# A change to a kernel

A Trainium2 kernel in Tile. Each change is traced through the code before it is run; then its result is given, and at the end why.

## The inputs

From the reference program:

~~~python
D_MODEL = 1024
BATCH = 1
SEQ = 1024
DEPTH = 2
N_A = DEPTH // 2
N_B = DEPTH - N_A
HEAD_DIM = 64
N_MIX_HEADS = 12
N_KV_GROUPS = 2
HEADS_PER_GROUP = N_MIX_HEADS // N_KV_GROUPS
N_MEM_HEADS = 4
N_MEM = 256
L_CMP = 32
CMP_STRIDE = 16
CMP_HIDDEN = 256
L_SEL = 64
TOP_N = 16
WINDOW = 512
Q_BLOCK = 128
D_FF = 2816
CONV_WIDTH = 3
ROPE_THETA = 10000.0
EPS = 1e-6
NEG = -1e30
FORCE_BONUS = 1e4
MIX_W = N_MIX_HEADS * HEAD_DIM
MEM_W = N_MEM_HEADS * HEAD_DIM
BRANCH_KV_W = 6 * N_KV_GROUPS * HEAD_DIM
GATE_W = 3 * N_MIX_HEADS
A_IN = MIX_W + BRANCH_KV_W + GATE_W + MEM_W
B_IN = MIX_W + MEM_W
SHARED_W = 2 * MIX_W + N_MIX_HEADS
kernel_name = "yoco_nsa_fox_hybrid"
_drawn_inputs = setup_inputs
def setup_inputs(seed: int = 0) -> dict:
    key = jax.random.key(seed)
    ks = jax.random.split(key, 24)
    f32 = jnp.float32
    nrm = lambda k, shape, scale: jax.random.normal(k, shape, f32) * scale
    return {
        "x": nrm(ks[0], (BATCH, SEQ, D_MODEL), 1.0),
        "mem": nrm(ks[1], (BATCH, N_MEM, D_MODEL), 1.0),
        "attn_norm": 1.0 + nrm(ks[2], (DEPTH, D_MODEL), 0.02),
        "ffn_norm": 1.0 + nrm(ks[3], (DEPTH, D_MODEL), 0.02),
        "mem_norm": 1.0 + nrm(ks[4], (DEPTH, D_MODEL), 0.02),
        "w_mem_kv": nrm(ks[5], (DEPTH, D_MODEL, 2 * MEM_W), D_MODEL ** -0.5),
        "w_o": nrm(ks[6], (DEPTH, MIX_W + MEM_W, D_MODEL), (MIX_W + MEM_W) ** -0.5),
        "w_up": nrm(ks[7], (DEPTH, D_MODEL, 2 * D_FF), D_MODEL ** -0.5),
        "conv_w": nrm(ks[8], (DEPTH, CONV_WIDTH, 2 * D_FF), CONV_WIDTH ** -0.5),
        "conv_b": nrm(ks[9], (DEPTH, 2 * D_FF), 0.01),
        "w_down": nrm(ks[10], (DEPTH, D_FF, D_MODEL), D_FF ** -0.5),
        "a_w_in": nrm(ks[11], (N_A, D_MODEL, A_IN), D_MODEL ** -0.5),
        "a_gate_b": nrm(ks[12], (N_A, GATE_W), 0.01),
        "a_cmp_pos": nrm(ks[13], (N_A, 2, L_CMP, HEAD_DIM), 0.1),
        "a_cmp_w1": nrm(ks[14], (N_A, 2, L_CMP * HEAD_DIM, CMP_HIDDEN), (L_CMP * HEAD_DIM) ** -0.5),
        "a_cmp_b1": nrm(ks[15], (N_A, 2, CMP_HIDDEN), 0.01),
        "a_cmp_w2": nrm(ks[16], (N_A, 2, CMP_HIDDEN, HEAD_DIM), CMP_HIDDEN ** -0.5),
        "a_cmp_b2": nrm(ks[17], (N_A, 2, HEAD_DIM), 0.01),
        "b_w_in": nrm(ks[18], (N_B, D_MODEL, B_IN), D_MODEL ** -0.5),
        "kv_norm": 1.0 + nrm(ks[19], (D_MODEL,), 0.02),
        "w_kv_shared": nrm(ks[20], (D_MODEL, SHARED_W), D_MODEL ** -0.5),
        "b_fgate": 3.0 + nrm(ks[21], (N_MIX_HEADS,), 0.1),
        "final_norm": 1.0 + nrm(ks[22], (D_MODEL,), 0.02),
    }
def setup_inputs(seed=0):
    import zlib
    import numpy as np
    out = dict(_drawn_inputs(seed))
    spreads = {}
    factors = {'attn_norm': 8.0,
     'ffn_norm': 2.77,
     'mem_norm': 8.0,
     'conv_b': 5.411,
     'a_gate_b': 8.0,
     'a_cmp_b1': 8.0,
     'a_cmp_b2': 8.0,
     'kv_norm': 8.0,
     'b_fgate': 7.574,
     'final_norm': 2.82}
    for name, (base, spread) in spreads.items():
        noise = np.random.default_rng([zlib.crc32(name.encode()), seed]).standard_normal(out[name].shape)
        drawn = base * np.exp(spread * noise) if base else spread * noise
        out[name] = __import__('jax').numpy.asarray(drawn.astype(out[name].dtype))
    for name, factor in factors.items():
        out[name] = (out[name] * factor).astype(out[name].dtype)
    return out
~~~

## The kernel

This version passes the check below. Parts that the changes do not touch are left out, as marked.

~~~python
import heapq
import math
from contextlib import ExitStack
import concourse.bass as bass
import concourse.tile as tile
from concourse import mybir
from concourse._compat import with_exitstack
F32 = mybir.dt.float32
F32R = mybir.dt.float32r
BF16 = mybir.dt.bfloat16
AF = mybir.ActivationFunctionType
ALU = mybir.AluOpType
# ... lines 13 to 15 left out
P = 128
D = 1024
S = 1024
NT = S // P
KT = D // P
CH = 512
NH = 12
NG = 2
NMH = 4
HD = 64
NMEM = 256
# ... lines 27 to 31 left out
C_ID, C_RV, C_NH, C_CAU, C_WIN, C_CMP, C_TRI, C_ONE = 0, 128, 129, 130, 258, 386, 898, 1026
C_W = 1154
def f32(ap):
    return ap.bitcast(F32)
class Plan:
    OVERLAP = {"ACT": 0.14, "DVE": 0.06}
    def __init__(self, **free):
        self.free, self.tasks, self.held = free, [], {}
    def add(self, eng, us, fn, deps=(), prio=0.0, acq=(), rel=()):
        t = {"eng": eng, "us": us, "fn": fn, "prio": prio, "acq": acq, "rel": rel, "id": len(self.tasks), "out": []}
        deps = {d["id"]: (d, w) for d, w in (d if isinstance(d, tuple) else (d, 0.1) for d in deps if d is not None)}
        t["wait"] = len(deps)
        for d, w in deps.values():
            d["out"].append((t, w))
        self.tasks.append(t)
        return t
    def can(self, t):
        free, held = self.free, self.held
# ... lines 50 to 63 left out
    def run(self):
        engines = ("SP", "POOL", "DVE", "ACT", "PE")
# ... lines 66 to 72 left out
        while True:
            for e in engines:
                skipped, q = [], ready[e]
                while q and not busy[e]:
# ... lines 77 to 83 left out
                    busy[e] = e != "SP"
# ... lines 85 to 105 left out
class Trunk:
    def __init__(self, ctx, tc, a, out):
        self.tc, self.nc, self.a, self.out = tc, tc.nc, a, out
        e = ctx.enter_context
        self.cp = e(tc.tile_pool(name="cp", bufs=1))
        self.wp = e(tc.tile_pool(name="wp", bufs=1))
        self.hp = e(tc.tile_pool(name="hp", bufs=1))
        self.pp = e(tc.tile_pool(name="pp", bufs=1, space=PSUM))
        self.dp = e(tc.tile_pool(name="dp", bufs=1, space=DRAM))
        self.uid = 0
    def nm(self, s):
        self.uid += 1
        return f"{s}_{self.uid}"
    def psa(self):
        return self.pp.tile([P, 2 * CH], F32, tag="psa", name=self.nm("psa"), bufs=2)
    def psb(self):
        return self.pp.tile([P, CH], F32, tag="psb", name=self.nm("psb"), bufs=4)
    def sb(self, pool, shape, dtype, tag, bufs):
        return pool.tile(shape, dtype, tag=tag, name=self.nm(tag), bufs=bufs)
    def wraw(self, shape):
        return self.sb(self.wp, shape, F32, "wr", 3)
    def whl(self, shape):
        return self.sb(self.wp, shape, F32R, "wh", 4), self.sb(self.wp, shape, F32R, "wl", 4)
    def hpair(self):
        return (self.sb(self.hp, [P, KT, CH], F32R, "hT", 4), self.sb(self.hp, [P, KT, CH], F32R, "hT", 4))
    def split(self, src, hi, lo, scale=None, low=None):
        nc = self.nc
        if scale is None:
            nc.scalar.activation(hi, src, AF.Copy)
            (low or nc.vector).tensor_tensor(lo, src, f32(hi), ALU.subtract)
        else:
            nc.scalar.activation(hi, src, AF.Copy, scale=scale)
            nc.vector.scalar_tensor_tensor(lo, src, scale, f32(hi), ALU.mult, ALU.subtract)
    def constants(self):
        nc, cp, a = self.nc, self.cp, self.a
        c = cp.tile([P, C_CAU], F32, name="consts")
        nc.sync.dma_start(c, a["consts"][:, 0:C_CAU])
        self.ident = c[:, C_ID:C_ID + P]
        self.rv = c[:, C_RV:C_RV + 1]
        self.m_cau = cp.tile([P, S], BF16, name="caub")
# ... lines 146 to 152 stand in the diff
        nc.vector.memset(self.m_win[:, P:4 * P], 0.0)
        nc.vector.tensor_copy(self.m_win[:, 0:P], m[:, P:2 * P])
        nc.vector.tensor_copy(self.m_win[:, 4 * P:], m[:, 0:P])
        self.m_cmp = keep.tile([P, NT, 64], BF16, name="cmpb")
        nc.vector.tensor_copy(self.m_cmp, m[:, 2 * P:].rearrange("p (t n) -> p t n", t=NT))
    def gain(self, pool, row, bufs=1):
        g = self.sb(pool, [P, D], F32, "gb", bufs)
        self.nc.sync.dma_start(g, row.to_broadcast([P, D]))
        return g
    def rstd(self, pool, x, junk):
        nc = self.nc
        ss = self.sb(pool, [P, 2], F32, "ss", 4)
        nc.scalar.activation(junk, x, AF.Square, accum_out=ss[:, 0:1])
        nc.vector.tensor_scalar(ss[:, 1:2], ss[:, 0:1], 1.0 / D, EPS, ALU.mult, ALU.add)
        r = self.sb(pool, [P, 1], F32, "rs", 4)
        nc.gpsimd.tensor_tensor(r, ss[:, 1:2], self.nhalf, ALU.pow)
        return r
    def norm_t(self, pool, x, gb, hi, lo, o):
        self.norm_turn(self.norm_x(pool, x, gb), hi, lo, o)
    def norm_x(self, pool, x, gb):
        nc = self.nc
        xn = self.sb(pool, [P, D], F32, "xn", 2)
        r = self.rstd(pool, x, xn)
        if gb is None:
            nc.vector.tensor_scalar(xn, x, r, None, ALU.mult)
        else:
            nc.vector.scalar_tensor_tensor(xn, x, r, gb, ALU.mult, ALU.mult)
        return xn
    def norm_turn(self, xn, hi, lo, o, wide=False):
        nc = self.nc
        if wide:
            pt = self.psa().rearrange("p (k t) -> p k t", k=KT)
            for kt in range(KT):
                nc.tensor.transpose(pt[:, kt, :], xn[:, kt * P:(kt + 1) * P], self.ident)
            self.split(pt, hi[:, :, o:o + P], lo[:, :, o:o + P])
            return
        for b in range(2):
            pt = self.psb().rearrange("p (k t) -> p k t", k=4)
            for k in range(4):
                kt = b * 4 + k
                nc.tensor.transpose(pt[:, k, :], xn[:, kt * P:(kt + 1) * P], self.ident)
# ... lines 194 to 207 left out
        for kt in range(KT):
            self.mm3(ps, wcol(kt), (h[c][0][:, kt, :], h[c][1][:, kt, :]), kt == 0, kt == KT - 1)
            if kt % 2:
                yield
    def load_cols(self, w, c0, width=P):
        raw = self.wraw([P, KT, width])
        self.nc.sync.dma_start(raw, w[:, c0:c0 + width].rearrange("(k p) n -> p k n", p=P))
        hi, lo = self.whl([P, KT, width])
        self.split(raw, hi, lo)
        return lambda kt: (hi[:, kt, :], lo[:, kt, :])
    def load_rows(self, w, k0, nk, cols, gcol=None, pool=None):
        width = sum(n for _, n in cols)
        raw = self.wraw([P, nk, width])
        o = 0
        for c0, n in cols:
            self.nc.sync.dma_start(raw[:, :, o:o + n], w[k0 * P:(k0 + nk) * P, c0:c0 + n].rearrange("(k p) n -> p k n", p=P))
            o += n
        if pool is None:
            hi, lo = self.whl([P, nk, width])
        else:
            hi, lo = (self.sb(pool, [P, nk, width], F32R, n, KT // nk) for n in ("bh", "bl"))
        if gcol is None:
            self.split(raw, hi, lo)
        else:
            for k in range(nk):
                g = gcol[:, k0 + k:k0 + k + 1]
                self.nc.scalar.activation(hi[:, k, :], raw[:, k, :], AF.Identity, scale=g)
                self.nc.vector.scalar_tensor_tensor(lo[:, k, :], raw[:, k, :], g, f32(hi[:, k, :]), ALU.mult, ALU.subtract)
        return hi, lo
    def load_block(self, w, cols, gcol=None, step=2, pool=None):
        tiles = [self.load_rows(w, k0, min(step, KT - k0), cols, gcol, pool) for k0 in range(0, KT, step)]
        def at(kt, c0, n):
            hi, lo = tiles[kt // step]
            return hi[:, kt % step, c0:c0 + n], lo[:, kt % step, c0:c0 + n]
# ... lines 242 to 248 stand in the diff
            xl = self.sb(pool, [P, D], F32, "xl", 2)
            nc.sync.dma_start(xl, a["mem"][0, t * P:(t + 1) * P, :])
            self.norm_t(pool, xl, gb, mh, ml, t * P)
            yield
        kd = self.dp.tile([2, NMH * HD, NMEM], F32, name=f"kmem{l}")
        vd = self.dp.tile([NMEM, NMH, 2 * HD], F32, name=f"vmem{l}")
        self.mem.append((kd, vd))
        k, v = self.psa(), self.psa()
        for k0 in range(0, KT, 2):
            hi, lo = self.load_rows(a["w_mem_kv"][l], k0, 2, [(0, 512)])
            for m in range(2):
                ms, ks = slice(m * P, (m + 1) * P), slice(m * CH, m * CH + NMEM)
                for i in range(2):
                    kt = k0 + i
                    first, last = kt == 0, kt == KT - 1
                    self.mm3(k[:, ks], (hi[:, i, ms], lo[:, i, ms]), (mh[:, kt, :], ml[:, kt, :]), first, last)
                    self.mm3(v[:, ks], (mh[:, kt, ms], ml[:, kt, ms]), (hi[:, i, NMEM:], lo[:, i, NMEM:]), first, last)
            yield
        for m in range(2):
            st = self.sb(pool, [P, 2, NMEM], F32R, "st", 2)
            self.split(k[:, m * CH:m * CH + NMEM], st[:, 0, :], st[:, 1, :])
            for i in range(2):
                nc.sync.dma_start(kd[i, m * P:(m + 1) * P, :], f32(st[:, i, :]))
            self.store_v(pool, v[:, m * CH:m * CH + NMEM], vd[m * P:(m + 1) * P], NMH)
    def store_v(self, pool, ps, dst, nh):
        st = self.sb(pool, [P, nh, 2, HD], F32R, "sv", 2)
        v = ps.rearrange("p (h d) -> p h d", d=HD)
        self.split(v, st[:, :, 0, :], st[:, :, 1, :])
        self.nc.sync.dma_start(dst, f32(st).rearrange("p h s d -> p h (s d)"))
    @staticmethod
    def groups(br):
        out, cur, off = [], [], 0
        def fit(off, n):
            if "joint" not in br:
# ... lines 283 to 382 left out
    def normalise(self, br, ii):
# ... lines 384 to 386 left out
        if ii is None:
# ... lines 388 to 390 left out
            nc.gpsimd.tensor_tensor(p, p, r.rearrange("p (i o) -> p i o", o=1).to_broadcast(list(p.shape)), ALU.mult)
# ... lines 392 to 442 left out
    def pace(steps, items):
# ... lines 444 to 451 left out
        for it, w in reversed(list(zip(items, size))):
# ... lines 453 to 456 left out
    def attention(self, ap, l, od, units, work, spare, lead=4, lag=2, lead_work=2):
        units = list(units)
# ... lines 459 to 539 left out
            if st and k < n_fill:
                owed += max(total, 0) / (n_fill - k)
                while owed >= 1 and work:
                    owed -= 1
                    advance()
            if 0 <= k - lag < len(steps):
                for part in range(len(steps[k - lag]["t"])):
                    self.value(steps[k - lag], part)
                if steps[k - lag]["end"]:
                    finish(k, steps[k - lag]["u"])
            if not work and whole and k % 4 == 0:
                operand()
            if k == units[-1]["start"]:
                w_o = self.load_block(self.a["w_o"][l], [(0, CH)])
        while whole:
            operand()
        assert not work and not later
        return oT, w_o
    @staticmethod
    def columns(n):
        return max(0.11, 0.004 + 0.435e-3 * n)
    def planned(self, ap, l, od, units, works, spare, lead):
        pl, steps, users, oT, done = Plan(psa=2, psb=4, pt=self.n_pt, wr=3), [], {}, [], {}
        for u in units:
            u["start"] = len(steps)
            u["steps"] = self.value_steps(u)
            for st in u["steps"]:
                st["k"] = len(steps)
                steps.append(st)
        n_fill, total, count = units[-spare]["start"], sum(w["n"] for w in works), 0
        loaded, last_pe = [], [None, None]
        for w in works:
            prio = [(count + i) * n_fill / total for i in range(w["n"])]
            count += w["n"]
# ... lines 574 to 580 stand in the diff
            brs = u["branches"]
            scored = brs if len(brs) == 1 else brs[0:2]
            for br in brs:
                tag, _, bufs = br["p"]
                same = users.setdefault(tag, [])
                br["before"] = same[-bufs] if len(same) >= bufs else None
                same.append(br)
            deps = [(done[n], 6.0) for n in u["needs"]] + [start]
            deps += [s_last[k - 2] if k > 1 else None, w_last[k - 3] if k > 2 else None, *(n_last[k - 4] if k > 3 else ())]
            deps += [x for i in u.get("takes", ()) for x in (s_last[i], w_last[i])]
            ld = pl.add("SP", 0.0, u["load"], deps, 0.0)
            ready = {}
            for i, br in enumerate(scored):
                due = min(st["k"] for st in u["steps"] if any(q[0] is br for q in st["ps"]))
                prio, joint, es = due - lead, br.get("joint"), []
                gs = self.groups(br)
                for j, g in enumerate(gs):
                    it = {"u": u, "br": br, "grp": g, "first": j == 0, "load": i == 0 and j == 0}
                    s_us = e_us = m_us = 0.0
                    for ii, o, n in g:
                        if joint:
                            segs = ([n - 192] if n > 192 else []) + [192]
                        else:
                            cuts = [o] + [b for b in (CH,) if o < b < o + n] + [o + n]
                            segs = [b - a for a, b in zip(cuts, cuts[1:])]
                        w = n - 64 if joint else n
                        s_us += 2 * sum(map(self.columns, segs))
                        m_us += 0.15 + 1.04e-3 * w + (0.22 if joint else 0)
                        e_us += 0.49 + 0.82e-3 * w + (0.33 if joint else 0)
                    if len(g) == 4 and self.even(br):
                        m_us = 0.15 + 1.04e-3 * sum(n for _, _, n in g)
                    s = pl.add("PE", s_us, lambda it=it: self.score(it), [s_prev, (ld, 4.0)], prio, ["psa"])
                    old = [r for b in (br, joint) if b and b["before"] for r in reads[id(b["before"])]]
                    kept = br["spans"][0][2] is None
# ... lines 615 to 622 left out
                for b in brs[i:i1]:
                    eng = "POOL" if b["on"] == "pool" else "DVE"
                    if eng == "POOL" and self.even(b):
                        n = 4 * (b["spans"][0][1] - b["spans"][0][0])
                        t = pl.add(eng, 0.4 + 1.65e-3 * n, lambda b=b: self.normalise(b, None), [sm], prio + 1)
                        ready.update({(id(b), ii): t for ii in range(4)})
# ... lines 629 to 633 left out
            n_last.append(list({t["id"]: t for t in ready.values()}.values()))
# ... lines 635 to 658 left out
        def both(load, mid, hi, lo, deps, prio):
            t = pl.add("SP", 0.0, load, deps, prio, ["wr"])
# ... lines 661 to 672 left out
            def add():
                self.nc.gpsimd.tensor_tensor(x["raw"][:, 0], x["raw"][:, 0], x["raw"][:, 1], ALU.add)
# ... lines 675 to 702 left out
    def plain_tasks(self, name, pool, h, load, split, dst, m, scale):
        nc, x = self.nc, {}
        def build(pl, prio, old, before, loaded):
            ld = pl.add("SP", 0.0, lambda: load(x), [before], 0.0, ["wr"])
# ... lines 707 to 737 left out
    def rope_tasks(self, name, pool, h, w, c0, dst, r0):
        nc, x = self.nc, {}
        def build(pl, prio, old, before, loaded):
            lds = []
            for b in range(2):
# ... lines 743 to 754 left out
                ld = pl.add("SP", 0.0, load, [before], 0.0, ["wr"])
# ... lines 756 to 760 left out
            for c in range(2):
# ... lines 762 to 766 left out
                tb = pl.add("SP", 0.0, tables, [pe, add or loaded[0].get("turned")], 0.0)
                for f in range(2):
# ... lines 769 to 779 left out
                    for half, (nm, op) in enumerate((("sin", ALU.subtract), ("cos", ALU.add))):
# ... lines 781 to 783 left out
                        def third(half=half, op=op):
                            nc.gpsimd.tensor_tensor(x["r", half], x["r", half], x["t"], op)
                        def hi(half=half):
                            x["st", half] = self.sb(pool, [P, 2, CH], F32R, "st", 2)
                            nc.scalar.activation(x["st", half][:, 0, :], x["r", half], AF.Copy)
                        def lo(half=half, s_=s_):
                            st = x["st", half]
                            nc.gpsimd.tensor_tensor(st[:, 1, :], x["r", half], f32(st[:, 0, :]), ALU.subtract)
                            for i in range(2):
                                nc.sync.dma_start(dst[i, half, r0:r0 + P, s_], f32(st[:, i, :]))
                        t = pl.add("DVE", 0.7, second, [pe, d], prio[n - 1], (), ["pb"] if half else ())
# ... lines 795 to 804 left out
    def mem_units(self, ap, qd, kv, tags, need, on):
        nc = self.nc
        kd, vd = kv
        for h in range(NMH):
            kv = {}
            for c in range(2):
                br = {"spans": {ii: (0, NMEM, None) for ii in range(4)}, "kb": P, "gate": None, "p": tags[c], "on": on}
                def load(h=h, c=c, br=br, kv=kv):
                    if c == 0:
                        kk = self.sb(ap, [P, NMEM], F32R, "mk", 1)
                        for i in range(2):
                            nc.sync.dma_start(f32(kk[i * HD:(i + 1) * HD, :]), kd[i, h * HD:(h + 1) * HD, :])
                        v = self.sb(ap, [P, 2, P], F32R, "mv", 1)
                        nc.sync.dma_start(f32(v), vd[:, h, :].rearrange("(t p) d -> p t d", p=P))
                        kv["k"], kv["v"] = kk, v
                    q = [self.sb(ap, [P, CH], F32R, f"qq{i}", self.n_q if i else 2) for i in range(2)]
                    for i in range(2):
                        for x in range(2):
                            p0 = (i ^ x) * HD
                            nc.sync.dma_start(f32(q[x][p0:p0 + HD, :]), qd[i, h * HD:(h + 1) * HD, c * CH:(c + 1) * CH])
                    v = kv["v"]
                    br.update(q=q, k=(kv["k"], kv["k"]), v=lambda j: v[:, j, :])
# ... lines 827 to 841 left out
    def rope_proj(self, pool, h, w, cols, dst, r0, table):
        nc = self.nc
        ws = self.rope_cols(w, cols)
        for c in range(2):
            s = slice(c * CH, (c + 1) * CH)
            cos = self.sb(pool, [P, CH], F32, "cos", 1)
            sin = self.sb(pool, [P, CH], F32, "sin", 1)
            for i, tb in enumerate((cos, sin)):
                nc.sync.dma_start(tb, self.a["rope"][2 * table + i, :, s])
            x1 = self.psb()
            yield from self.proj_c(x1, ws[0], h, c)
            r1 = self.sb(pool, [P, CH], F32, "rt0", 1)
            r2 = self.sb(pool, [P, CH], F32, "rt1", 1)
            nc.vector.tensor_tensor(r1, x1, cos, ALU.mult)
            nc.vector.tensor_tensor(r2, x1, sin, ALU.mult)
            x2 = self.psb()
            yield from self.proj_c(x2, ws[1], h, c)
            for half, (r, tb, op) in enumerate(((r1, sin, ALU.subtract), (r2, cos, ALU.add))):
                t = self.sb(pool, [P, CH], F32, "rt2", 1)
                nc.vector.tensor_tensor(t, x2, tb, ALU.mult)
                nc.gpsimd.tensor_tensor(r, r, t, op)
                st = self.sb(pool, [P, 2, CH], F32R, "st", 2)
                self.split(r, st[:, 0, :], st[:, 1, :], None, nc.gpsimd)
                for i in range(2):
                    nc.sync.dma_start(dst[i, half, r0:r0 + P, s], f32(st[:, i, :]))
    def plain_proj(self, pool, h, wcol, dst, m, scale=None):
        for c in range(2):
            ps = self.psb()
            yield from self.proj_c(ps, wcol, h, c)
            st = self.sb(pool, [P, 2, CH], F32R, "st", 2)
            self.split(ps, st[:, 0, :], st[:, 1, :], scale)
            for i in range(2):
                self.nc.sync.dma_start(dst[i, m * P:(m + 1) * P, c * CH:(c + 1) * CH], f32(st[:, i, :]))
    def compress(self, pool, h, w, kind, ct):
        nc, a = self.nc, self.a
        ps = self.proj_t(self.load_cols(w, 768 + kind * P), h)
        yield
        pos = self.sb(pool, [P, 32], F32, "cpos", 1)
        with nc.allow_non_contiguous_dma(reason="small"):
            for g in range(NG):
                nc.sync.dma_start(pos[g * HD:(g + 1) * HD, :], a["a_cmp_pos"][0, kind].rearrange("l d -> d l"))
        uh = self.sb(pool, [P, 16, NG * 64], F32R, "m8", 4)
# ... lines 884 to 890 stand in the diff
                gs = slice(g * HD, (g + 1) * HD)
                blk = ps[gs, :].rearrange("p (n l two) -> p l n two", two=2, l=8)
                for par in range(2):
                    nc.vector.tensor_tensor(u[par * HD:(par + 1) * HD, :, g, 0:63], blk[:, :, hf:hf + 63, par],
                                            posv[gs, ls, par:par + 1].to_broadcast([HD, 8, 63]), ALU.add)
            self.split(u.rearrange("p l g n -> p l (g n)"), uh[:, ls, :], ul[:, ls, :])
        yield
        h1 = self.psb()[:, 0:256]
        for b in range(4):
            hi, lo = self.load_rows(a["a_cmp_w1"][0, kind], b * 4, 4, [(0, 256)])
            for i in range(4):
                l = b * 4 + i
                self.mm3(h1, (uh[:, l, :], ul[:, l, :]), (hi[:, i, :], lo[:, i, :]), l == 0, l == 15)
        bb = self.sb(pool, [P, 256 + HD], F32, "cb", 1)
        nc.sync.dma_start(bb[:, 0:256], a["a_cmp_b1"][0, kind:kind + 1, :].to_broadcast([P, 256]))
        nc.sync.dma_start(bb[:, 256:], a["a_cmp_b2"][0, kind:kind + 1, :].to_broadcast([P, HD]))
        h1s = self.sb(pool, [P, 256], F32, "ch", 1)
        nc.vector.tensor_tensor(h1s, h1, bb[:, 0:256], ALU.add)
        nc.scalar.activation(h1s, h1s, AF.Gelu_apprx_tanh)
        yield
        tp = self.psb()[:, 0:256].rearrange("p (k n) -> p k n", k=2)
        for k2 in range(2):
            nc.tensor.transpose(tp[:, k2, :], h1s[:, k2 * P:(k2 + 1) * P], self.ident)
        th = self.sb(pool, [P, 2, 2, P], F32R, "cth", 1)
        self.split(tp, th[:, 0], th[:, 1])
        w2 = self.sb(pool, [P, 2, HD], F32, "cw2", 1)
        nc.sync.dma_start(w2, a["a_cmp_w2"][0, kind].rearrange("(k p) n -> p k n", p=P))
        w2s = self.sb(pool, [P, 2, 2, HD], F32R, "cw2s", 1)
        self.split(w2, w2s[:, 0], w2s[:, 1])
        yield
        o = self.psb()[:, 0:HD]
        for k2 in range(2):
            self.mm3(o, (th[:, 0, k2, :], th[:, 1, k2, :]), (w2s[:, 0, k2, :], w2s[:, 1, k2, :]), k2 == 0, k2 == 1)
        res = self.sb(pool, [P, HD], F32, "cres", 2)
        nc.vector.tensor_tensor(res, o, bb[:, 256:], ALU.add)
        yield
        if kind == 0:
# ... lines 928 to 934 left out
            for d in range(2):
                nc.vector.tensor_tensor(dup[:, d, 0:32], t[:, 0], t[:, 1], ALU.subtract)
                nc.vector.tensor_tensor(dup[:, d, 32:64], t[:, 2], t[:, 3], ALU.add)
            yield
            tp = self.psb()[:, 0:P]
            nc.tensor.transpose(tp, dup.rearrange("p d f -> p (d f)"), self.ident)
            kv = tp.rearrange("p (g n) -> p g n", g=NG)
            kh = pool.tile([P, NG, 64], F32R, name="kh")
            nc.scalar.activation(kh, kv, AF.Copy)
            nc.vector.tensor_copy(self.kc[0:HD], f32(kh[0:HD]))
            nc.vector.tensor_tensor(self.kc[HD:], kv[HD:], f32(kh[HD:]), ALU.subtract)
        else:
            for g in range(NG):
                vf = pool.tile([64, HD], F32, tag="vf", name=f"vf{g}", bufs=2)
                nc.vector.tensor_copy(vf, res[g * 64:(g + 1) * 64, :])
                self.split(vf, self.vc[0:64, g, 0, :], self.vc[0:64, g, 1, :])
                nc.vector.tensor_copy(self.vc[64:, g], f32(self.vc[0:64, g]))
    def layer0_proj(self, cpool):
        nc, a, tc = self.nc, self.a, self.tc
        w = a["a_w_in"][0]
        self.mem = []
        self.qd0 = self.dp.tile([2, 2, NH * 32, S], F32, name="qd0")
        self.kd0 = self.dp.tile([2, 2, 4 * 32, S], F32, name="kd0")
        self.vd0 = self.dp.tile([S, 4, 2 * HD], F32, name="vd0")
        self.qm0 = self.dp.tile([2, NMH * HD, S], F32, name="qm0")
        self.gates = self.cp.tile([P, 2, NH * 3, 4], F32, name="gates")
        self.kc = self.cp.tile([P, NG, 64], F32R, name="kc")
        self.vc = self.cp.tile([P, NG, 2, HD], F32R, name="vc")
        with tc.tile_pool(name="l0p", bufs=1) as pool:
            h = [self.hpair() for _ in range(2)]
            xs = []
            def load_x(t):
                xs.append(self.sb(pool, [P, D], F32, "xl", 2))
                nc.sync.dma_start(xs[t], a["x"][0, t * P:(t + 1) * P, :])
# ... lines 969 to 975 stand in the diff
            norm(0)
            for t in range(NT):
                if t + 1 < NT:
                    load_x(t + 1)
                    norm(t + 1)
                ps = self.psb()[:, 0:292]
                hh, hl = h[t // 4]
                o = (t % 4) * P
                for kt in range(KT):
                    self.mm3(ps, (hh[:, kt, o:o + P], hl[:, kt, o:o + P]), wv(kt, 0, 292), kt == 0, kt == KT - 1)
                self.store_v(pool, ps[:, 0:256], self.vd0[t * P:(t + 1) * P], 4)
                nc.vector.tensor_tensor(self.gates[:, t // 4, :, t % 4], ps[:, 256:292], gbias, ALU.add)
            nc.scalar.activation(self.gates, self.gates, AF.Sigmoid)
            g0 = self.gates[:, 0].rearrange("p (h b) i -> p h b i", b=3)[:, :, 0, 0]
            nc.vector.tensor_scalar(g0, g0, self.rv, None, ALU.mult)
            self.masks(pool, cpool)
            ct = pool.tile([P, 2, 32], F32, name="ct")
            nc.sync.dma_start(ct, a["rope_cmp"])
            comp = [self.compress(pool, h, w, kind, ct) for kind in range(2)]
            mems = [self.mem_kv(pool, l) for l in range(2)]
            keys = self.rope_proj(cpool, h, w, [(1024, 128), (1280, 128)], self.kd0, 0, 0)
            first = self.rope_proj(cpool, h, w, [(0, 256)], self.qd0, 0, 1)
            order = "k cc kkk m kkk dd kkkk m kkk c kkk m d q m c q m c q m d q m d q n c q n d q n c q n d qq n qq n q n qqqqqq"
# ... lines 999 to 1007 stand in the diff
    def layer0(self):
        with self.tc.tile_pool(name="l0c", bufs=1) as cpool:
            return self.layer0_attn(cpool, self.layer0_proj(cpool))
    def layer0_attn(self, cpool, h):
        od = self.o_dram(0)
        w = self.a["a_w_in"][0]
        self.n_pt, self.n_q = 3, 2
        with self.tc.tile_pool(name="l0a", bufs=1) as ap:
            def mem_q(m):
                def load(x):
                    x["raw"] = self.wraw([P, KT, P])
                    self.nc.sync.dma_start(x["raw"], w[:, 1572 + m * P:1700 + m * P].rearrange("(k p) n -> p k n", p=P))
                def hi(x):
                    x["hl"] = self.whl([P, KT, P])
                    x["w"] = lambda kt: tuple(t[:, kt, :] for t in x["hl"])
                    self.nc.scalar.activation(x["hl"][0], x["raw"], AF.Copy)
                def lo(x):
                    self.nc.gpsimd.tensor_tensor(x["hl"][1], x["raw"], f32(x["hl"][0]), ALU.subtract)
# ... lines 1026 to 1032 stand in the diff
            for i, k in enumerate((12, 18, 24, 28)):
                if i:
# ... lines 1035 to 1041 stand in the diff
            kk, vv = {}, {}
            vc = self.vc[:, g].rearrange("n s d -> n (s d)")
            for h in range(g * 6, g * 6 + 6):
                for c in range(2):
                    sp_c = {ii: (0, 64, self.m_cmp[:, c * 4 + ii, :]) for ii in range(4)}
                    sp_w = {}
                    for ii in range(4):
                        i = c * 4 + ii
                        k0 = max(0, i - 4) * P
                        sp_w[ii] = (k0, (i + 1) * P, self.m_win if i >= 4 else self.m_cau[:, S - (i + 1) * P:])
                    brs = [{"spans": self.causal(c, self.m_cau), "kb": P, "p": t_s[c], "on": "pool"},
                           {"spans": sp_w, "kb": P, "p": t_w[c], "on": "pool"},
                           {"spans": sp_c, "kb": 64, "p": t_c, "on": "pool"}]
# ... lines 1055 to 1071 stand in the diff
                                for x in range(2):
                                    p0 = (i ^ x) * HD + half * 32
                                    nc.sync.dma_start(f32(q[x][p0:p0 + 32, :]), self.qd0[i, half, h * 32:(h + 1) * 32, c * CH:(c + 1) * CH])
                        gt = self.gates[:, c, h * 3:(h + 1) * 3, :]
                        for b in range(2):
                            k = kk[b] if b else kk[b].rearrange("p t n -> p (t n)")
                            brs[b].update(q=q, k=(k, k), v=lambda j, v=vv[b]: v[:, j, :], gate=gt[:, 1 + b, :])
                        brs[2].update(v=lambda j: vc, gate=gt[:, 0, :])
                    yield {"branches": brs, "load": load, "needs": [("q", h // 4)] if h >= 4 else [], "at": (h, c)}
    def slot(self, pool, tag, bufs):
        return self.sb(pool, [P, 2, 4, CH], F32R, tag, bufs)
    def out_proj(self, l, oT, pool, fx, up):
        nc, a = self.nc, self.a
        (oT, w), B, late, gb = oT, up.B, [], None
        for n in range(2):
            if n:
                w = self.load_block(a["w_o"][l], [(CH, CH)])
                gb = self.wraw([P, D])
                nc.sync.dma_start(gb, a["ffn_norm"][l:l + 1, :].to_broadcast([P, D]))
                up.load(0)
            for t in range(NT):
                ps = self.psb()
                oh, ol = oT[t // 4]
                o = (t % 4) * P
                for kt in (0, 1, 2, 3, 4, 6, 7, 5):
                    self.mm3(ps, (oh[:, kt, o:o + P], ol[:, kt, o:o + P]), w(kt, 0, CH), kt == 0, kt == 5)
                if n == 0 and t == NT - 1:
                    up.conv_turn()
                if n and t == NT - 1:
                    up.split_a(0)
                xs = self.x[:, t, n * CH:(n + 1) * CH]
                nc.vector.tensor_tensor(xs, ps, xs, ALU.add)
                turns, late = late, self.norm_part(pool, fx, l, t, gb, B) if n else []
                if n and t in (2, 4):
                    (up.sums_21 if t == 2 else up.sums_34)(0)
                if n and t == 1:
                    turns, late = [], turns + late
                for f in turns:
                    f()
        up.load(1)
        up.first(0)
# ... lines 1113 to 1134 left out
    def norm_part(self, pool, fx, l, t, gb, B):
# ... lines 1136 to 1138 left out
        r = self.rstd(pool, xt, self.sb(pool, [P, D], BF16, "junk", 1))
        nc.vector.scalar_tensor_tensor(xt, xt, r, gb, ALU.mult, ALU.mult)
# ... lines 1141 to 1161 left out
    def layer1_turn(self, h, t, xn, wide):
        if t == 0:
            h += [self.hpair() for _ in range(2)]
        self.norm_turn(xn, h[t // 4][0], h[t // 4][1], (t % 4) * P, wide)
    def layer1_gains(self, pool):
# ... lines 1167 to 1169 left out
        nc.sync.dma_start(graw[8:16, :], a["attn_norm"][1].rearrange("(k p) -> k p", p=P))
# ... lines 1171 to 1198 left out
    def forget(self, pool, z):
        nc = self.nc
        n = NT * NH
# ... lines 1202 to 1217 left out
        nc.sync.dma_start(tri, self.a["consts"][:, C_TRI:])
# ... lines 1219 to 1222 left out
        offs = pool.tile([P, NT, NH], F32, name="offs")
        nc.vector.memset(offs[:, 0, :], 0.0)
        for i in range(1, NT):
# ... lines 1226 to 1239 left out
    def layer1_attn(self, h, gc):
# ... lines 1241 to 1243 left out
        with self.tc.tile_pool(name="l1a", bufs=1) as ap:
# ... lines 1245 to 1254 left out
            fox = list(self.units1(ap))
            mem = list(self.mem_units(ap, self.qd1[:, NH * HD:, :], self.mem[1], [("ps0", 1280, 2)] * 2, lambda h: ("q", 6 + h // 2), "dve"))
# ... lines 1257 to 1260 left out
    def units1(self, ap):
# ... lines 1262 to 1274 left out
        for h in range(NH):
            kv = {}
            for c in range(2):
                br = {"spans": self.causal(c, self.m_cau), "kb": P, "gate": None, "p": t_s[c], "on": "dve"}
                def load(h=h, c=c, kv=kv, br=br):
                    hs, cs = slice(h * HD, (h + 1) * HD), slice(c * CH, (c + 1) * CH)
                    kx, x = ky[h % 2], qx[c]
                    if c == 0:
                        kk = self.sb(ap, [P, S], F32R, "kk", 2)
                        for dup in range(2):
                            nc.sync.dma_start(f32(kk[dup * HD:(dup + 1) * HD, :]), self.kd1[0, hs, :])
                        nc.sync.dma_start(f32(kx[0:HD, :]), self.kd1[1, hs, :])
                        nc.sync.dma_start(f32(kx[HD + 2:HD + 4, :]), self.dd[2:4, h, :])
                        v = self.sb(ap, [P, NT, P], F32R, "vv", 2)
                        nc.sync.dma_start(f32(v), self.vd1[:, h, :].rearrange("(t p) d -> p t d", p=P))
                        kv["k"], kv["v"] = kk, v
# ... lines 1291 to 1296 left out
                    br.update(q=(q, x), k=(kv["k"], kx), v=lambda j: v[:, j, :])
                yield {"branches": [br], "load": load, "needs": [("k", h // 2), ("q", h // 2)], "at": (h, c)}
    def final(self, pool, gb, t):
        nc = self.nc
        xn = self.sb(pool, [P, D], F32, "xn", 3)
        r = self.rstd(pool, self.x[:, t, :], xn)
        nc.vector.scalar_tensor_tensor(xn, self.x[:, t, :], r, gb, ALU.mult, ALU.mult)
        nc.sync.dma_start(self.out[0, t * P:(t + 1) * P, :], xn)
    def residual(self, pool, src):
        self.x = pool.tile([P, NT, D], F32, name=self.nm("x"))
        for t in range(NT):
            self.nc.sync.dma_start(self.x[:, t, :], src[t * P:(t + 1) * P, :])
    def gated(self, l, oT, src, fx):
        tc = self.tc
        with tc.tile_pool(name=f"e{l}", bufs=1) as ep:
            up = Up(self, l, ep)
            with tc.tile_pool(name=f"x{l}", bufs=1) as xp:
# ... lines 1314 to 1316 left out
            with tc.tile_pool(name=f"u{l}", bufs=1) as late, tc.manual_schedule(engines={mybir.EngineType.DVE, mybir.EngineType.Activation}):
                up.run(late, down)
        return down
    def down_all(self, l, down, pool, each, last):
        self.x = pool.tile([P, NT, D], F32, name=self.nm("x"))
# ... lines 1322 to 1332 left out
    def middle(self, oT):
# ... lines 1334 to 1336 left out
        with tc.tile_pool(name="fx0", bufs=1) as fx:
            down = self.gated(0, oT, a["x"][0], fx)
            with tc.tile_pool(name="l1v", bufs=1) as vp:
                fb = vp.tile([P, NH], F32, name="fb")
                z = vp.tile([P, NT, NH], F32, name="z")
                self.layer1_dram()
                with tc.tile_pool(name="y0", bufs=1) as yp:
                    def each(j):
                        if j == 0:
                            nc.sync.dma_start(fb, a["b_fgate"].rearrange("(o n) -> o n", o=1).to_broadcast([P, NH]))
# ... lines 1347 to 1363 left out
                with tc.tile_pool(name="l1w", bufs=1) as wp:
                    w1 = self.load_block(wkv, [(1146, 390)], got["g"][:, 0:8], pool=wp)
                    for t in range(4, NT):
                        self.layer1_v(vp, h, 0, t, got["w"], self.psb()[:, 0:390], fb, z)
                    forget = self.forget(wp, z)
                    for t in range(NT):
# ... lines 1370 to 1373 left out
    def run(self):
        a, tc = self.a, self.tc
        self.constants()
        self.xd = self.dp.tile([S, D], F32, name="xd")
        self.xm = [self.dp.tile([S, D], F32, name=f"xm{l}") for l in range(2)]
        oT = self.layer1_attn(*self.middle(self.layer0()))
        with tc.tile_pool(name="fx1", bufs=1) as fx:
            down = self.gated(1, oT, self.xd, fx)
            with tc.tile_pool(name="y1", bufs=1) as yp:
                gb = []
                def each(j):
                    if j == 0:
                        gb.append(self.gain(yp, a["final_norm"].rearrange("(o n) -> o n", o=1)))
                    if j % 3 == 2:
                        self.final(yp, gb[0], j // 3)
                self.down_all(1, down, yp, each, lambda: None)
                for t in range(3, NT):
                    self.final(yp, gb[0], t)
# ... lines 1392 to 1484 left out
        s, add = self.st[n], self.k.nc.vector.tensor_tensor
# ... lines 1486 to 1523 left out
        add = self.k.nc.gpsimd.tensor_tensor
# ... lines 1525 to 1544 left out
        for slot, f in ((148, down.claim_x), (150, down.claim_x), (152, down.claim_h), (154, down.claim_h), (156, down.claim_h),
                        (158, down.claim_x), (160, down.claim_h)):
            at(slot, f)
        at(151, down.fetch, 3)
        for slot, n in ((151, 1), (153, 2), (155, 3), (159, 4)):
# ... lines 1550 to 1561 left out
        for slot in range(7 * NF + 13):
# ... lines 1563 to 1648 left out
    def add(self, i):
        for banks in ((), (self.banks, self.chain))[i] if i < 2 else (self.banks,):
            for p in range(4):
                for rows, col in self.PRODUCTS[i][3]:
                    xs = self.k.x[:, rows * 4 + p, col * CH:(col + 1) * CH]
                    self.k.nc.vector.tensor_tensor(xs, banks[p], xs, ALU.add)
# ... lines 1655 to 1657 left out
def shape_constants():
# ... lines 1659 to 1664 left out
    c[:, C_CAU:C_CAU + P] = np.where(k <= p, 0, NEG)
    c[:, C_WIN:C_WIN + P] = np.where(k > p, 0, NEG)
    n = np.arange(64)[None, :]
    for i in range(NT):
        ok = (16 * n + 31 <= i * P + p) & (n < 63)
        c[:, C_CMP + i * 64:C_CMP + (i + 1) * 64] = np.where(ok, 0, NEG)
    c[:, C_TRI:C_TRI + P] = p <= k
# ... lines 1672 to 1674 left out
    half = HD // 2
    inv = (10000.0 ** (-np.arange(half) / half)).astype(f)
# ... lines 1677 to 1682 left out
_INS = ["x", "mem", "attn_norm", "ffn_norm", "mem_norm", "w_mem_kv", "w_o", "w_up", "conv_w", "conv_b", "w_down",
        "a_w_in", "a_gate_b", "a_cmp_pos", "a_cmp_w1", "a_cmp_b1", "a_cmp_w2", "a_cmp_b2", "b_w_in", "kv_norm",
        "w_kv_shared", "b_fgate", "final_norm"]
def kernel(**inputs):
# ... lines 1687 to 1692 left out
    given.update(shape_constants())
# ... lines 1694 to 1696 left out
    out = nc.dram_tensor("out_0_dram", (1, S, D), F32, kind="ExternalOutput").ap()
# ... lines 1698 to 1701 left out
~~~

## The check

Each version is built for the chip and then run in the instruction-level simulator with its race detector on. The run must end, and the outputs must be finite and agree with the reference within bounds. A version can fail by a data race, a semaphore race, a deadlock, NaN or inf, wrong values, a read of memory that it has not written, or a refusal by the build. The simulator fills memory that was never written with NaN and refuses most reads of bytes that still belong to an earlier tile. Tile gives a tile its slot at its first write; tiles of one tag take their slots in the order in which the code first writes them, while other ready work may be reordered; a deadlock over slots is found when the kernel is built.

## Change 1, to the kernel above

~~~diff
--- before.py
+++ after.py
@@ -146,7 +146,7 @@
         nc.vector.memset(self.m_cau[:, :S - P], 0.0)
         self.nhalf = c[:, C_NH:C_NH + 1]
     def masks(self, pool, keep):
-        nc, m = self.nc, pool.tile([P, C_TRI - C_CAU], F32, name="masks")
+        nc, m = self.nc, self.sb(pool, [P, D], F32, "xl", 2)[:, 0:C_TRI - C_CAU]
         nc.sync.dma_start(m, self.a["consts"][:, C_CAU:C_TRI])
         nc.vector.tensor_copy(self.m_cau[:, S - P:], m[:, 0:P])
         self.m_win = keep.tile([P, 5 * P], BF16, name="winb")
@@ -242,7 +242,7 @@
         return at
     def mem_kv(self, pool, l):
         nc, a = self.nc, self.a
-        gb = self.gain(pool, a["mem_norm"][l:l + 1, :], 2)
+        gb = self.gain(pool, a["mem_norm"][l:l + 1, :])
         mh = self.sb(pool, [P, KT, NMEM], F32R, "m8", 4)
         ml = self.sb(pool, [P, KT, NMEM], F32R, "m8", 4)
         for t in range(NMEM // P):
@@ -574,7 +574,7 @@
             pe, stored = w["build"](pl, prio, last_pe[-2], loaded[-1] if loaded else None, loaded)
             last_pe.append(pe)
             done[w["name"]] = stored
-        start = pl.add("SP", 15.0, lambda: None)
+        start = pl.add("SP", 6.0, lambda: None)
         s_last, w_last, n_last, s_prev, t_prev, v_prev = [], [], [], None, None, None
         reads, outs = {}, {}
         for k, u in enumerate(units):
@@ -884,7 +884,7 @@
         ul = self.sb(pool, [P, 16, NG * 64], F32R, "m8", 4)
         posv = pos.rearrange("p (l two) -> p l two", two=2)
         for hf in range(2):
-            u = self.sb(pool, [P, 8, NG, 64], F32, "cu", 1)
+            u = self.sb(pool, [P, D], F32, "xn", 2).rearrange("p (l g n) -> p l g n", l=8, g=NG)
             ls = slice(hf * 8, (hf + 1) * 8)
             nc.vector.memset(u[:, :, :, 63:64], 0.0)
             for g in range(NG):
@@ -969,7 +969,7 @@
             def norm(t):
                 self.norm_t(pool, xs[t], gb, h[t // 4][0], h[t // 4][1], (t % 4) * P)
             load_x(0)
-            gb = self.gain(pool, a["attn_norm"][0:1, :], 2)
+            gb = self.gain(pool, a["attn_norm"][0:1, :])
             wv = self.load_block(w, [(1152, 128), (1408, 164)])
             gbias = pool.tile([P, NH * 3], F32, name="gbias")
             nc.sync.dma_start(gbias, a["a_gate_b"].to_broadcast([P, NH * 3]))
@@ -999,9 +999,12 @@
             gens = {"k": keys, "q": first, "c": comp[0], "d": comp[1], "m": mems[0], "n": mems[1]}
             for name in order.replace(" ", ""):
                 next(gens[name], None)
+                if name == "n" and not hasattr(self, "first_keys"):
+                    self.first_keys, self.first_values = self.keys0(cpool, 0), self.values0(cpool, 0)
             for g in (comp[0], comp[1], mems[0], mems[1], first):
                 for _ in g:
                     pass
+            self.keys0_cmp(self.first_keys, 0)
         return h
     def o_dram(self, l):
         return [self.dp.tile([2, NH * HD + NMH * HD, CH], F32, name=f"o{l}_{c}") for c in range(2)]
@@ -1026,7 +1029,7 @@
                 return self.plain_tasks(("m", m), cpool, h, load, [("ACT", 1.05, hi), ("POOL", 1.95, lo)], self.qm0, m, QSC)
             works = [self.rope_tasks(("q", 1), cpool, h, w, 256, self.qd0, P), mem_q(0),
                      self.rope_tasks(("q", 2), cpool, h, w, 512, self.qd0, 2 * P), mem_q(1)]
-            nsa = list(self.units0(ap))
+            nsa = list(self.units0(ap, cpool))
             mem = list(self.mem_units(ap, self.qm0, self.mem[0], [("pm", 1024, 2)] * 2, lambda h: ("m", h // 2), "pool"))
             units = nsa[:12] + mem[0:2] + nsa[12:16] + mem[2:4] + nsa[16:20] + mem[4:6] + nsa[20:22] + mem[6:8] + nsa[22:]
             units[14]["takes"] = [11]
@@ -1035,7 +1038,24 @@
                     units[k]["takes"] = [last]
                 last = k + 1
             return self.planned(ap, 0, od, units, works, 6, 5)
-    def units0(self, ap):
+    def keys0(self, pool, g):
+        kk = {}
+        for b in range(2):
+            kk[b] = self.sb(pool, [P, NT, 192] if b else [P, NT, P], F32R, f"kk{b}", 1)
+            for i in range(2):
+                for half in range(2):
+                    p0, r0 = i * HD + half * 32, (b * NG + g) * 32
+                    self.nc.sync.dma_start(f32(kk[b][p0:p0 + 32, :, 0:P]), self.kd0[i, half, r0:r0 + 32, :].rearrange("r (t n) -> r t n", n=P))
+        return kk
+    def keys0_cmp(self, kk, g):
+        self.nc.vector.tensor_copy(kk[1][:, :, P:], f32(self.kc[:, g, :]).rearrange("p (o n) -> p o n", o=1).to_broadcast([P, NT, 64]))
+    def values0(self, pool, g):
+        vv = {}
+        for b in range(2):
+            vv[b] = self.sb(pool, [P, NT, P], F32R, "vv", 2)
+            self.nc.sync.dma_start(f32(vv[b]), self.vd0[:, b * NG + g, :].rearrange("(t p) d -> p t d", p=P))
+        return vv
+    def units0(self, ap, cpool):
         nc = self.nc
         t_s, t_w, t_c = [("ps0", 1280, 1), ("ps1", 3328, 1)], [("pw0", 1280, 1), ("pw1", 2560, 1)], ("pc", 256, 2)
         for g in range(NG):
@@ -1055,17 +1075,10 @@
                     brs[1]["joint"] = brs[2]
                     def load(g=g, h=h, c=c, kk=kk, vv=vv, vc=vc, brs=brs):
                         if not kk:
-                            for b in range(2):
-                                kk[b] = self.sb(ap, [P, NT, 192] if b else [P, NT, P], F32R, f"kk{b}", 1)
-                                for i in range(2):
-                                    for half in range(2):
-                                        p0, r0 = i * HD + half * 32, (b * NG + g) * 32
-                                        nc.sync.dma_start(f32(kk[b][p0:p0 + 32, :, 0:P]), self.kd0[i, half, r0:r0 + 32, :].rearrange("r (t n) -> r t n", n=P))
-                                if b:
-                                    nc.vector.tensor_copy(kk[b][:, :, P:], f32(self.kc[:, g, :]).rearrange("p (o n) -> p o n", o=1).to_broadcast([P, NT, 64]))
-                                vt = self.sb(ap, [P, NT, P], F32R, "vv", 2)
-                                nc.sync.dma_start(f32(vt), self.vd0[:, b * NG + g, :].rearrange("(t p) d -> p t d", p=P))
-                                vv[b] = vt
+                            kk.update(self.keys0(cpool, g) if g else self.first_keys)
+                            vv.update(self.values0(cpool, g) if g else self.first_values)
+                            if g:
+                                self.keys0_cmp(kk, g)
                         q = [self.sb(ap, [P, CH], F32R, f"qq{i}", self.n_q if i else 2) for i in range(2)]
                         for i in range(2):
                             for half in range(2):
~~~

### Trace

**1. Hunks.**
- `masks`: the private 3 KiB tile becomes columns 0:768 of a tile of tag `xl` (bufs 2).
- `mem_kv`: its `gb` goes from 2 bufs to 1.
- `planned`: `start` costs 6.0 instead of 15.0.
- `compress`: `u` moves from tag `cu` to tag `xn` (bufs 2), seen through a rearrange.
- `layer0_proj`: its `gb` goes to 1 buf.
- Order loop: `first_keys` and `first_values` are loaded after the first `n`; `keys0_cmp` runs after the drains.
- `units0` and the helpers: `kk0`, `kk1` and `vv` live in `cpool` instead of `ap`.

**2. Does the mask slice fit and hold the right columns?** `C_CAU` is 130 and `C_TRI` is 898, so the width is 768, under D = 1024. The readers are `m[:, 0:P]`, `m[:, P:2 * P]` and `m[:, 2 * P:]`. The last is 512 columns, which is 8 × 64 for `"p (t n) -> p t n"`. The DMA writes all 768 columns, and columns 768:1024 are never read.

`xl` is written in the order xs[0]..xs[7], masks, then the mem tiles. Masks takes the slot of xs[6], whose readers are the norm instructions of t = 6, traced before it. The first mem `xl` takes the slot of xs[7], and the second follows the mask copies, which wait only on the mask DMA. No cycle arises.

**3. One `gb` buffer: can two gains be wanted at once?** The gains come in the order attn, mem 0, mem 1.
- The attn gain is last read in `norm(7)`, before the order loop.
- `mem_kv(0)` writes its gain at the first `m` and reads it at t = 0 and t = 1, that is in the first two `m` steps.
- `mem_kv(1)` starts at the first `n`, which stands after seven `m`s.

Each gain's last reader is traced before the next gain's first write. Both callers in `l0p` now use the default of 1, so the tag is consistent. The slot wait is always on earlier work.

**4. Does `u` in an `xn` slot have every element written?** 1024 = 8 × 2 × 64, so the rearrange gives n = 64. `nc.vector.memset(u[:, :, :, 63:64], 0.0)` covers column 63 on all partitions. For g = 0 and 1 and par = 0 and 1, `u[par * HD:(par + 1) * HD, :, g, 0:63]` covers columns 0..62 on partitions 0..63 and 64..127. So `split` reads only fresh data, and merging `(g n)` stays contiguous.

Is a `u` held across a yield while a mem norm wants `xn`? Both hf trips and their splits stand between two yields. `norm_x` and `norm_turn` in `mem_kv` likewise finish within one step. Two slots in written order suffice. The operands are fp32 as before, with the same start partitions.

**5. Are the keys in `kd0` before `keys0` reads them?** The `proj_c` loop shown yields on odd kt, 4 times. `rope_proj` calls it twice per c, so 8 yields per c and 16 in all. The k's before the first `n` are 1 + 3 + 3 + 4 + 3 + 3 = 17. The 16th step stops after the last projection of c = 1. The 17th runs the trailing loop, with its stores `dst[i, half, r0:r0 + P, s]`, to the end. With no slack to spare, both halves of `kd0` are traced before the first read.

`keys0(cpool, 0)` reads rows 0:32 for b = 0 and 64:96 for b = 1, all inside the 128 stored rows. The Trainium skill's DMA page says a queue does not order a read after an earlier write; only the completion semaphore does. `kd0` is a pool tile, so the framework tracks that dependency and sets the wait. `vd0` is stored in full by `store_v` for t = 0..7, before the loop.

**6. Is `kc` written before `keys0_cmp`?** `kc` is written at the end of the kind 0 branch of `compress`: `self.kc[0:HD]`, then `self.kc[HD:]`. The drain loop runs `comp[0]` to its end, and `self.keys0_cmp(self.first_keys, 0)` follows it. The copy writes columns 128:192 of `kk1`; the DMAs wrote 0:128. Together they fill all 192 on all partitions: p0 takes 0, 32, 64 and 96. Source and destination shapes are [P, 8, 64], from the same expression as the removed line.

**7. Names and the second group.** `self.first_keys` is set at the first `n`, and the order string has several, so `load` for g = 0 finds it. `hasattr` stops a second load. `kk.update(...)` fills the closure dict before `kk[b]` is used.

For g = 1, `keys0(cpool, 1)` takes the only `kk0` and `kk1` slots, and `values0` both `vv` slots. The readers of the g = 0 tiles must be emitted first. `units[14]["takes"] = [11]` survives: unit 14, the first of `nsa[12:]`, depends on `s_last` and `w_last` of unit 11, the last g = 0 NSA unit. The write order changes from kk0, vv, kk1, copy, vv to kk0, kk1, vv, vv, copy. Every slot waits only on units up to 11, so the new order adds no cycle.

**8. Does `start` at 6.0 break an order?** It is a cost in the planner, and unit loads depend on it. Unit loads may now be emitted earlier among the works. The data they need is gated by `needs`: h ≥ 4 waits on `("q", h // 4)`. Heads 0..3 are the first 128 rows, which `first` stored. The mem units' `need` function names the `mem_q` tasks. PSUM counts sit in `Plan(psa=2, psb=4, ...)`, unchanged. The visible SBUF tags of works (`st`, `wr`, `wh`, `wl`) and unit loads (`qq0`, `qq1`, `kk`, `vv`, `mk`, `mv`) are disjoint. Part of `Plan` is left out.

**9. Space while `l0p` is open.** Added: 4096 + 6144 + 8192 = 18432 bytes. Removed: 3072 + 4096 + 4096 = 11264. Growth is 7168. The attention phase only moves the same bytes from `ap` to `cpool`.

Visible totals:
- `cp`: 520 + 2048 + 1152 + 512 + 1024 = 5256.
- `wp`: 12288 + 32768 = 45056.
- `hp`: 65536.
- `cpool`: 18432 of rope and `st`, 2304 of masks, and the new 18432, giving 39168.
- `l0p`: `m8` 32768, `xl` 8192, `xn` 8192, `gb` 4096, `sv` 4096, `st` 4096, and small tiles of about 8000, giving about 69440.

The sum is about 224456, or 219.2 KiB. The Trainium skill's SBUF page gives 224 KiB active (229376 bytes) and about 208 KiB (212992) after the descriptor scratch. The same sum for the earlier version is 217288, already above 212992, and that version builds. So the limit here is not 208 KiB, or the visible sizes are not all held at once. Against 229376 about 4900 bytes remain, and the left-out compress tiles (`dup`, of 512 bytes, and `t`) must fit in that. The exact limit is not printed, so this stays an open risk.

**10. Weighing.** No ordering or coverage fault was found. The riskiest new access is the early read of `kd0` in `keys0`; it closes by the 17th `k` standing before the first `n`, with the tracked stores behind `nc.sync.dma_start(dst[i, half, r0:r0 + P, s], ...)`. The remaining doubt is a refusal for space, with a slot deadlock far behind. The forecast is that the version passes.

Verdict before the run: it passes the check (chance of passing: 83 in 100).

### Result

The version deadlocked.

~~~text
DeadlockException: Deadlock detected!
Tile cb_175_1116 (needed by I-1117, InstDMACopy from kernel.py::905) is waiting for a slot of tag 'cb' of pool 'l0p' (bufs=1); all of that tag's slots are held by cb_151_975.
Tile gb_214_1326 (needed by I-1327, InstDMACopy from kernel.py::160) is waiting for a slot of tag 'gb' of pool 'l0p' (bufs=1); all of that tag's slots are held by gb_101_685.
Tile cw2s_204_1279 (needed by I-1280, InstActivation from kernel.py::134) is waiting for a slot of tag 'cw2s' of pool 'l0p' (bufs=1); all of that tag's slots are held by cw2s_192_1187.
Tile vv_727_4333 (needed by I-4334, InstDMACopy from kernel.py::1056) is waiting for a slot of tag 'vv' of pool 'l0c' (bufs=2); all of that tag's slots are held by vv_225_1363, vv_226_1365.
Tile xl_227_1383 (needed by I-1384, InstDMACopy from kernel.py::250) is waiting for a slot of tag 'xl' of pool 'l0p' (bufs=2); all of that tag's slots are held by xl_129_856, xl_217_1330.
Tile xn_130_858 (needed by I-860, InstActivation from kernel.py::165) is waiting for a slot of tag 'xn' of pool 'l0p' (bufs=2); all of that tag's slots are held by xn_120_795, xn_121_803.
Tile m8_118_793 (needed by I-801, InstActivation from kernel.py::134) is waiting for a slot of tag 'm8' of pool 'l0p' (bufs=4); all of that tag's slots are held by m8_102_687, m8_103_688, m8_97_649, m8_98_650.
Tile sin_184_1139 (needed by I-1141, InstDMACopy from kernel.py::850) is waiting for a slot of tag 'sin' of pool 'l0c' (bufs=1); all of that tag's slots are held by sin_127_834.
Tile wh_149_959 (needed by I-961, InstActivation from kernel.py::134) is waiting for a slot of tag 'wh' of pool 'wp' (bufs=4); all of that tag's slots are held by wh_140_905, wh_143_923, wh_146_941, wh_85_564.
Tile wr_166_1062 (needed by I-1063, InstDMACopy from kernel.py::223) is waiting for a slot of tag 'wr' of pool 'wp' (bufs=3); all of that tag's slots are held by wr_148_957, wr_159_1013, wr_163_1044.
[cut]
~~~

## Trying a fix

The cut message shows `xn_130` blocked by `xn_120` and `xn_121`, and `m8_118` blocked by four `m8` tiles. Recounted from `order`, `xn_120` and `xn_121` are the `u` tiles of `comp[1]`; `m8_118` is its `uh`. Their split needs the slots of `m8_97` and `m8_98`, which `comp[0]` frees only through the `h1` products of its third step. That `h1` `psb` tile is written after those of the second mem norm, which needs `xn_130`: a cycle set off by putting `u` under `xn`. `wh_149` waits behind the same `h1`. A repair can keep `u` out of `xn` and `xl`. Restoring `cu` costs 4096 bytes of scarce SBUF; tag `gb` has the same size, and its preceding mem gain is freed without `comp[1]`.

~~~diff
--- before.py
+++ after.py
@@ -885,5 +885,5 @@
         posv = pos.rearrange("p (l two) -> p l two", two=2)
         for hf in range(2):
-            u = self.sb(pool, [P, D], F32, "xn", 2).rearrange("p (l g n) -> p l g n", l=8, g=NG)
+            u = self.sb(pool, [P, D], F32, "gb", 1).rearrange("p (l g n) -> p l g n", l=8, g=NG)
             ls = slice(hf * 8, (hf + 1) * 8)
             nc.vector.memset(u[:, :, :, 63:64], 0.0)
~~~

The `gb` order becomes attention gain, two `u`, mem 0 gain, two `u`, mem 1 gain. The second mem norm can take `xn` and finish, so `h1` runs, frees `m8`, and lets the waiting splits complete. The mem 1 gain follows them without feeding back. No bytes are added. The risks are an unseen wait in left-out projection code, the already tight SBUF total, and a later fault in the relocated keys; none outweighs the closed cycle. Chance of passing: 82 in 100.

The patched version passed the check.

The run confirms that, with `u` off `xn`, the build ends and the check passes; the patched version was not run on a chip. The `psb` link is inferred from the write-order rule and was not tested alone; the printed part of the message names no `psb` tile. The patch cures the cycle without new bytes. It gives up overlap: both halves of `u` share one slot, kind 1's `u` waits for mem 0's second norm, and mem 1's gain waits for `u`. Another place to mend may be `order`, with the third `c` before `dd`; that was not run.

## Why change 1 failed

The rule under "The check" decides: tiles of one tag are first written in code order. `norm_turn` takes its `psb` tiles in the second `m`, before `h1 = self.psb()[:, 0:256]` takes its own in the third `c`, so a norm that cannot start holds `h1` back. Before the change a waiting `u` held only the slot of `cu`, which no norm uses, and `xn` stayed free.

On a chip. The build stops while the instructions are being ordered, so no program exists and nothing reaches a chip.

The trace in hindsight. Step 4 went wrong. It asked whether a `u` is held across a yield, answered that "Both hf trips and their splits stand between two yields", and concluded "Two slots in written order suffice". That treats position in the code as completion: a split traced before the yield can still be waiting for its destination slot.

No step asked who holds the slots of `m8`, which the diff leaves alone; step 9 counts only its bytes. `compress` takes two of its four slots per kind and `mem_kv` two per layer, so `dd` must wait for readers traced in the later `c`.

Step 3's "The slot wait is always on earlier work" holds for the direct wait only. Earlier work can itself wait on later work, as `dd` does here.

Step 10 set a slot deadlock "far behind" on this basis. Its doubt about space did not come true: the patched version, which adds no bytes to the failing one, was built and passed.

To carry over. When a private tile is moved into a shared tag, list what its last reader must wait for, other tags' slots included, and check whether any of that is freed only by code that itself waits for the shared tag's next user, directly or through the write order of another tag.
